# A change to a kernel

A Trainium2 kernel in raw Bass. Each change is traced through the code before it is run; then its result is given, and at the end why.

## The inputs

From the reference program:

~~~python
D_MODEL = 2048
BATCH = 1
SEQ = 256
DEPTH = 2
CHUNK = 64
N_A = DEPTH // 2
N_B = DEPTH - N_A
POOL_WINDOWS = (2, 4, 8, 16)
N_POOL_GROUPS = len(POOL_WINDOWS)
POOL_GC = D_MODEL // N_POOL_GROUPS
HEAD_DIM = 64
N_HEADS = D_MODEL // HEAD_DIM
KV_HEADS = N_HEADS // 8
GROUP = N_HEADS // KV_HEADS
WINDOW = 128
WIN_CHUNKS = WINDOW // CHUNK
ROT_DIM = HEAD_DIM // 4
ROPE_THETA = 500000.0
D_FF = ((8 * D_MODEL // 3 + 255) // 256) * 256
EPS = 1e-5
NEG = -1e30
kernel_name = "yoco_pool_swa_sink_hybrid"
_drawn_inputs = setup_inputs
def setup_inputs(seed: int = 0) -> dict:
    key = jax.random.key(seed)
    ks = jax.random.split(key, 16)
    f32 = jnp.float32
    D, F = D_MODEL, D_FF
    nrm = lambda k, shape, fan: jax.random.normal(k, shape, f32) * (fan ** -0.5)
    gain = lambda k, shape: 1.0 + 0.02 * jax.random.normal(k, shape, f32)
    return {
        "x": jax.random.normal(ks[0], (BATCH, SEQ, D), f32),
        "pool_norm": gain(ks[1], (N_A, D)),
        "pool_w": nrm(ks[2], (N_A, N_POOL_GROUPS, POOL_GC, POOL_GC), POOL_GC),
        "pool_b": 0.02 * jax.random.normal(ks[3], (N_A, N_POOL_GROUPS, POOL_GC), f32),
        "pool_scale": 0.5 + 0.1 * jax.random.normal(ks[4], (N_A, D), f32),
        "kv_norm": gain(ks[5], (D,)),
        "w_kv": nrm(ks[6], (D, 2 * KV_HEADS * HEAD_DIM), D),
        "attn_norm": gain(ks[7], (N_B, D)),
        "w_q": nrm(ks[8], (N_B, D, N_HEADS * HEAD_DIM), D),
        "sinks": jax.random.normal(ks[9], (N_B, N_HEADS), f32),
        "w_o": nrm(ks[10], (N_B, N_HEADS * HEAD_DIM, D), N_HEADS * HEAD_DIM),
        "ffn_norm": gain(ks[11], (DEPTH, D)),
        "w_gate": nrm(ks[12], (DEPTH, D, F), D),
        "w_up": nrm(ks[13], (DEPTH, D, F), D),
        "w_down": nrm(ks[14], (DEPTH, F, D), F),
        "final_norm": gain(ks[15], (D,)),
    }
def setup_inputs(seed=0):
    import zlib
    import numpy as np
    out = dict(_drawn_inputs(seed))
    spreads = {}
    factors = {'pool_norm': 5.41,
     'pool_b': 4.382,
     'kv_norm': 8.0,
     'attn_norm': 8.0,
     'sinks': 8.0,
     'ffn_norm': 2.925,
     'final_norm': 2.751}
    for name, (base, spread) in spreads.items():
        noise = np.random.default_rng([zlib.crc32(name.encode()), seed]).standard_normal(out[name].shape)
        drawn = base * np.exp(spread * noise) if base else spread * noise
        out[name] = __import__('jax').numpy.asarray(drawn.astype(out[name].dtype))
    for name, factor in factors.items():
        out[name] = (out[name] * factor).astype(out[name].dtype)
    return out
~~~

## The kernel

This version passes the check below. Parts that the changes do not touch are left out, as marked.

~~~python
from contextlib import ExitStack
import numpy as np
import concourse.bass as bass
from concourse import mybir
F32 = mybir.dt.float32
F32R = mybir.dt.float32r
ALU = mybir.AluOpType
ACT = mybir.ActivationFunctionType
AX_X = mybir.AxisListType.X
P = 128
D = 2048
S = 256
F = 5632
C = 512
T = S // P
KD = D // P
# ... lines 17 to 20 left out
CHUNK = 64
NCH = S // CHUNK
DH = 64
GROUPS = 4
HPG = 8
PAIRS = HPG // 2
ROT = DH // 4
# ... lines 28 to 36 left out
    for k0, a, b in loads:
        out += [(k0, a, 0), (k0 + a, b, a * C)]
    return out
UNITS_D = units_of(LOADS_D)
UNITS_F = units_of(LOADS_F)
UD, UF = len(UNITS_D), len(UNITS_F)
LAP_POOL = 0
LAP_GU = [1, 44]
LAP_DOWN = [23, 66]
LAP_KV = 35
LAP_Q = 36
LAP_O = 40
JOB_GU = [4, 39]
JOB_DOWN = [26, 61]
JOB_KV = 30
# ... lines 52 to 63 stand in the diff
G_POOL, G_FFN0, G_FFN1, G_KV, G_ATTN = range(5)
def trunk(nc, x, pool_w, pool_rows, w_kv, w_q, w_o, w_gate, w_up, w_down, final_norm,
          gain_cols, sink_rows, bands, rope, out):
    def rows(w):
# ... lines 68 to 75 left out
    with ExitStack() as ctx:
        top = [(nc.sbuf_base + 31) // 32 * 32]
        def at(name, shape, dt, offset):
            return nc.alloc_sbuf_tensor_at(name, shape, dt, offset=offset)
# ... lines 80 to 87 left out
        xT_hi, o_xhi = place("xT_hi", [P, KD, S], F32R)
        xT_lo, o_xlo = place("xT_lo", [P, KD, S], F32R)
# ... lines 90 to 95 left out
        ident, _ = place("ident", [P, P], F32)
# ... lines 97 to 105 left out
        mx, _ = place("mx", [P, 2, PAIRS], F32)
# ... lines 107 to 111 left out
        rden, _ = place("rden", [P, 2, PAIRS], F32)
        pT_hi, pT_lo = hT_hi[:, 0:KD, :], hT_lo[:, 0:KD, :]
        oT_hi, oT_lo = hT_hi[:, 0:KD, :], hT_lo[:, 0:KD, :]
        free_hi, free_lo = o_hi + 4 * KD * S, o_lo + 4 * KD * S
        xb = at("xb", [P, T, D], F32, free_hi)
        scale_b = at("scale_b", [P, D], F32, free_hi + 4 * T * D)
        bias_b = at("bias_b", [P, D], F32, free_lo)
        band = at("band", [P, len(WINDOWS), BANDW + P], F32, free_lo + 4 * D)
        band_r = at("band_r", [P, len(WINDOWS), BANDW + P], F32, free_lo + 4 * (D + 1088))
        vecs = at("vecs", [NBLK, 2, C], F32, o_hi)
        bprod = at("bprod", [NBLK, C], F32, o_hi + 4 * 2 * C)
        vec_r = at("vec_r", [NBLK, 2, 2, C], F32R, o_hi + 4 * 4 * C)
        pick = at("pick", [NBLK, NBLK, P], F32, free_lo + 4 * (D + 2 * 1088 + T * C))
# ... lines 125 to 136 stand in the diff
        xsq0 = at("xsq0", [P, D], F32, o_xlo)
        xsq1 = at("xsq1", [P, D], F32, o_xhi)
        hsq = at("hsq", [P, T, C], F32, top_ysc)
        gfin = at("gfin", [P, D], F32, o_xlo)
        res = at("res", [P, T, D], F32, o_xhi)
        assert top[0] <= nc.sbuf_usable_end, top[0] - nc.sbuf_usable_end
        acc = ctx.enter_context(nc.psum_tensor("acc", [P, 8, C], F32))
        BIAS_BANK = (4, 5, 2, 3)
        TURN, WORK = 4, 6
        def sem(name):
            return ctx.enter_context(nc.semaphore(name))
# ... lines 148 to 151 left out
        job_out = sem("job_out")
        t_full = [sem(f"t_full{b}") for b in range(2)]
        t_hi = [sem(f"t_hi{b}") for b in range(2)]
        t_free = [sem(f"t_free{b}") for b in range(2)]
# ... lines 156 to 179 left out
        mix_free = sem("mix_free")
        ysc_done = sem("ysc_done")
        rope_step = sem("rope_step")
        kv_ready = sem("kv_ready")
        q_ready = sem("q_ready")
        s_full = sem("s_full")
        stat = sem("stat")
        sinkd_ready = sem("sinkd_ready")
        p_exp = sem("p_exp")
        den_step = sem("den_step")
        p_norm = sem("p_norm")
        tile0_done = sem("tile0_done")
        last_step = sem("last_step")
# ... lines 193 to 195 left out
        def pair_bank(pair, t):
            return acc[:, bass.ds(2 * pair + t, 1), :].rearrange("p a n -> p (a n)")
        block = ctx.enter_context(nc.Block())
        @block.sync
        def _(sp):
            for t in range(T):
                for half in range(2):
                    cols = slice(half * D // 2, (half + 1) * D // 2)
                    sp.dma_start(h[:, t, cols], x_v[:, t, cols]).then_inc(x_in[2 * t + half], 16)
            sp.dma_start(band[:, :, :], bands).then_inc(band_in, 16)
            sp.dma_start(gains[:, :, :], gain_cols).then_inc(gains_in, 16)
            def load(lap, i, w, k0, tiles, col):
# ... lines 208 to 211 left out
                sp.dma_start(raw[:, slot, 0:tiles * C].rearrange("p (k n) -> p k n", k=tiles),
                             w[:, k0:k0 + tiles, bass.ds(col, C)]).then_inc(raw_in[slot], 16)
# ... lines 214 to 234 left out
            for n in range(0, 16, 2):
                job, i = O_FIRST[n]
# ... lines 237 to 251 left out
        def _(ac):
            def round_hi(lap, i, tiles, off, gain=None, k0=0):
                if i % 2 == 0:
                    ac.wait_ge(raw_in[(i // 2) % RING], 16 * (lap + i // 8 + 1))
                used = 8 * lap + i - RING + 1
                if not isinstance(used, int) or used > 0:
                    ac.wait_ge(unit_used, used)
                slot = raw[:, (i // 2) % RING, off:off + tiles * C]
                if gain is None:
                    nc.scalar.activation(w_hi[:, i % RING, 0:tiles * C], slot, ACT.Copy).then_inc(hi_ready, 1)
                    return
                for kk in range(tiles):
                    last = nc.scalar.activation(w_hi[:, i % RING, kk * C:(kk + 1) * C],
                                                slot[:, kk * C:(kk + 1) * C], ACT.Copy,
                                                scale=gains[:, gain, k0 + kk:k0 + kk + 1])
                last.then_inc(hi_ready, 1)
            def turn_hi(fill, dst, k, gain=None):
                for b in range(2):
                    ac.wait_ge(t_full[b], fill + 1)
# ... lines 271 to 274 left out
                    else:
                        for a in range(2):
                            kk = k + 2 * b + a
# ... lines 278 to 280 left out
            def mix_hi_part(g):
                for b in range(2):
                    ac.wait_ge(mix_full, 2 * g + b + 1)
                    for a in range(2):
                        kk = 4 * g + 2 * b + a
# ... lines 286 to 288 left out
            def squares(job, c, blk):
                ac.wait_ge(job_out, job + 1)
                for t in range(T):
                    if not isinstance(blk, int) or blk + t > 0:
                        ac.wait_ge(sq_done, 2 * blk + t)
                    else:
                        ac.wait_ge(warm, 1)
                    nc.scalar.activation(sqdump[:, :], hblk[:, t, :], ACT.Square,
                                         accum_out=sumsq[:, t, bass.ds(c, 1)]).then_inc(sq_done, 1)
            def root(n, t=None):
                cols = slice(0, T) if t is None else slice(t, t + 1)
                ac.wait_ge(total_ready, n + 1)
                nc.scalar.activation(rms[:, cols], total[:, cols], ACT.Sqrt, bias=eps[:, :],
                                     scale=1.0 / D).then_inc(rms_ready, 1)
            def gate_out(l, j):
                job = JOB_GU[l] + 2 * j
                ac.wait_ge(unit_used, 8 * (LAP_GU[l] + 2 * j) + UD)
                if isinstance(j, int):
                    ac.wait_ge(r_ready, 2 + 2 * l)
                    ac.wait_ge(h_stored, [4, 12][l])
                for t in range(T):
                    last = nc.scalar.activation(act[:, t, :], acc[:, 2 * (JOB_GU[l] % 2) + t, :], ACT.Silu,
                                                scale=r[:, t:t + 1])
                last.then_inc(job_out, 1)
            nc.scalar.dma_start(vecs[:, :, :], pool_rows).then_inc(scale_in, 16)
            ac.wait_ge(consts_ready, 1)
            nc.scalar.activation(sqdump[:, 0:1], eps[:, :], ACT.Sqrt).then_inc(warm, 1)
            ac.wait_ge(ident_ready, 2)
            nc.scalar.activation(pick_r[:, :, :], pick[:, :, :], ACT.Copy).then_inc(pick_ready, 1)
            ac.wait_ge(scale_in, 16)
            nc.scalar.activation(vec_r[:, 0, 0, :], vecs[:, 0, :], ACT.Copy).then_inc(vec_hi, 1)
            ac.wait_ge(bprod_ready, 1)
            nc.scalar.activation(vec_r[:, 1, 0, :], bprod[:, :], ACT.Copy).then_inc(vec_hi, 1)
            for t in range(T):
                ac.wait_ge(x_in[2 * t], 16)
# ... lines 324 to 326 left out
            for c in range(NBLK):
                ac.wait_ge(spread, c + 1)
                nc.scalar.activation(scale_b[:, c * C:(c + 1) * C], acc[:, c, :], ACT.Copy).then_inc(scale_ready, 1)
            def bias_out(c):
                ac.wait_ge(spread, NBLK + c + 1)
                nc.scalar.activation(bias_b[:, c * C:(c + 1) * C], acc[:, BIAS_BANK[c], :],
                                     ACT.Copy).then_inc(bias_ready, 1)
            ac.wait_ge(gains_in, 16)
# ... lines 335 to 346 left out
            def gate_up(l, j, first):
                lap = LAP_GU[l] + 2 * j
# ... lines 349 to 368 left out
            def down(l, b, first):
                lap = LAP_DOWN[l] + 3 * b
                for i, (k0, tiles, off) in enumerate(UNITS_F):
# ... lines 372 to 376 left out
                    if not first and i == 5:
                        if l == 0:
                            turn_hi(FILL_DOWN + b - 1, xT_hi, 4 * b - 4)
                        squares(JOB_DOWN[l] + b - 1, b - 1, BLK_DOWN[l] + b - 1)
            gate_up(0, 0, True)
            with ac.Fori(1, NFB) as j:
                gate_up(0, j, False)
            down(0, 0, True)
            with ac.Fori(1, NBLK) as b:
                down(0, b, False)
            def exps(item):
                g, n = item // NCH, item % NCH
                keys = CHUNK if n == 0 else 2 * CHUNK
                e = n % 2
# ... lines 391 to 401 stand in the diff
            def q_out(job, dst):
                pair = job % 2
                for t in range(T):
# ... lines 405 to 433 stand in the diff
                    exps(NCH * g + 1)
                if s == 6:
                    prob_turn(g, 0)
                    exps(NCH * g + 2)
                if s == 7:
                    o_hi_part(g, 0)
                    exps(NCH * g + 3)
# ... lines 441 to 444 left out
            for i, (k0, tiles, off) in enumerate(UNITS_D):
                round_hi(LAP_KV, i, tiles, off, G_KV, k0)
                if i == 5:
                    turn_hi(FILL_DOWN + 3, xT_hi, 12)
# ... lines 449 to 451 left out
            for g in range(GROUPS):
                for i, (k0, tiles, off) in enumerate(UNITS_D):
                    round_hi(LAP_Q + g, i, tiles, off, G_ATTN, k0)
                    if i == 2:
                        ac.wait_ge(unit_used, 8 * (LAP_Q + g))
                        if g == 0:
                            ac.wait_ge(r_ready, 3)
                            for half, t in ((0, 1), (1, 0)):
# ... lines 460 to 473 stand in the diff
                        attention_step(g - 2, i + 5)
                    if g >= 1 and i >= 5:
                        attention_step(g - 1, i - 3)
            for n, (job, i) in enumerate(O_FIRST):
                k0, tiles, off = UNITS_D[i]
# ... lines 479 to 485 stand in the diff
                if n >= 5:
                    attention_step(3, n - 3)
            for b in range(2, NBLK):
                for i, (k0, tiles, off) in enumerate(UNITS_D):
                    round_hi(LAP_O + b, i, tiles, off)
                    c = {(2, 3): 0, (2, 6): 1, (3, 5): 2}.get((b, i))
                    if c is not None:
                        turn_hi(FILL_O + c, xT_hi, 4 * c, G_FFN1)
                        squares(JOB_O + c, c, BLK_O + c)
            gate_up(1, 0, True)
            with ac.Fori(1, NFB) as j:
                gate_up(1, j, False)
            ac.wait_ge(sq_done, 2 * BLK_DOWN[1])
            nc.scalar.activation(sqdump[:, 0:1], eps[:, :], ACT.Sqrt).then_inc(warm, 1)
            ac.wait_ge(warm, 2)
# ... lines 501 to 503 left out
            ac.wait_ge(h_stored, 4 * NBLK - 1)
            for t in range(T):
                root(4 + t, t)
                ac.wait_ge(r_ready, 5 + t)
                nc.scalar.activation(res[:, t, 0:2 * C], h[:, t, 0:2 * C], ACT.Copy,
                                     scale=r[:, t:t + 1]).then_inc(res_ready, 1)
        @block.vector
        def _(ve):
            def split_lo(lap, i, tiles, off, gain=None, k0=0):
                ve.wait_ge(hi_ready, 8 * lap + i + 1)
# ... lines 514 to 529 left out
            def turn_lo(fill_hi, dst, hi, k, gain=None):
                for b in range(2):
# ... lines 532 to 540 left out
                    last.then_inc(t_free[b], 1)
# ... lines 542 to 547 left out
            def pool_out(g):
# ... lines 549 to 559 left out
                last.then_inc(job_out, 1)
            def hblk_free(blk, fill):
                if fill is not None:
                    ve.wait_ge(t_full[1], fill + 1)
                ve.wait_ge(sq_done, 2 * blk)
                ve.wait_ge(h_stored, blk)
            def residual_out(pair, c, used, blk, fill):
# ... lines 567 to 571 left out
                last.then_inc(job_out, 1)
# ... lines 573 to 578 left out
            def up_out(l, j):
                job = JOB_GU[l] + 2 * j + 1
                pair = (JOB_GU[l] + 1) % 2
                ve.wait_ge(unit_used, 8 * (LAP_GU[l] + 2 * j) + 2 * UD)
                ve.wait_ge(job_out, job)
# ... lines 584 to 587 left out
                last.then_inc(job_out, 1)
# ... lines 589 to 624 left out
            def gate_up(l, j, first):
                lap = LAP_GU[l] + 2 * j
# ... lines 627 to 650 left out
            def down(l, b, first):
                lap = LAP_DOWN[l] + 3 * b
                for i, (k0, tiles, off) in enumerate(UNITS_F):
# ... lines 654 to 658 left out
                    if not first and i == 2:
                        pair = (JOB_DOWN[l] + b - 1) % 2
                        residual_out(pair, b - 1, 8 * lap, BLK_DOWN[l] + b - 1,
                                     FILL_DOWN + b - 2 if l == 0 else None)
                    if not first and i == 5 and l == 0:
                        turn_lo(HI_DOWN + b - 1, xT_lo, xT_hi, 4 * b - 4)
# ... lines 665 to 669 left out
                down(0, b, False)
            def row_stats(item):
                g, n = item // NCH, item % NCH
                keys = CHUNK if n == 0 else 2 * CHUNK
# ... lines 674 to 680 stand in the diff
                                               in1=nsink[:, heads], op0=ALU.mult, op1=ALU.min).then_inc(stat, 1)
                ve.wait_ge(stat, 2 * item + 2)
                nc.vector.tensor_tensor(sinkd[:, e, :], sink[:, heads], nmax[:, e, :],
                                        ALU.add).then_inc(sinkd_ready, 1)
            def normalise(item):
                n = item % NCH
                keys = CHUNK if n == 0 else 2 * CHUNK
                e = n % 2
                ve.wait_ge(p_exp, item + 1)
                nc.vector.tensor_tensor(den[:, e, :], rsum[:, e, :], esink[:, e, :], ALU.add).then_inc(den_step, 1)
                ve.wait_ge(den_step, 2 * item + 1)
                nc.vector.reciprocal(rden[:, e, :], den[:, e, :]).then_inc(den_step, 1)
                ve.wait_ge(den_step, 2 * item + 2)
# ... lines 694 to 706 stand in the diff
                for e in range(2):
                    n = 2 * half + e
                    ve.wait_ge(t_hi[e], HI_G + 2 * g + half + 1)
                    cols = slice(n * CHUNK, (n + 1) * CHUNK)
                    nc.vector.tensor_tensor(oT_lo[:, PAIRS * g:PAIRS * (g + 1), cols],
                                            acc[:, TURN + e, 0:PAIRS * CHUNK].rearrange("p (a s) -> p a s", a=PAIRS),
# ... lines 713 to 722 stand in the diff
                if s == 5:
                    normalise(NCH * g)
                    row_stats(NCH * g + 2)
                    normalise(NCH * g + 1)
                if s == 6:
                    prob_turn(g, 0)
                    row_stats(NCH * g + 3)
                    normalise(NCH * g + 2)
                if s == 7:
                    o_lo_part(g, 0)
                    normalise(NCH * g + 3)
                if s == 8:
                    prob_turn(g, 1)
                if s == 9:
                    o_lo_part(g, 1)
            for i, (k0, tiles, off) in enumerate(UNITS_D):
# ... lines 739 to 741 left out
                if i == 5:
                    turn_lo(HI_DOWN + 3, xT_lo, xT_hi, 12)
                if i == 6:
                    sum_up(BLK_DOWN[0] + 3)
            for g in range(GROUPS):
                for i, (k0, tiles, off) in enumerate(UNITS_D):
                    split_lo(LAP_Q + g, i, tiles, off, G_ATTN, k0)
                    if g == 0 and i == 0:
# ... lines 750 to 756 stand in the diff
                        attention_step(g - 2, i + 5)
                    if g >= 1 and i >= 5:
                        attention_step(g - 1, i - 3)
            for n, (job, i) in enumerate(O_FIRST):
                k0, tiles, off = UNITS_D[i]
                split_lo(LAP_O, n, tiles, (n % 2) * 2 * C)
# ... lines 763 to 785 left out
            for t in range(T):
# ... lines 787 to 801 left out
                ve.wait_ge(r_ready, 5 + t)
                ve.wait_ge(last_step, 3 * t + 3)
                nc.vector.tensor_scalar(res[:, t, 3 * C:], hblk[:, t, :], r[:, t:t + 1], None, ALU.mult)
                nc.vector.tensor_scalar(res[:, t, 2 * C:3 * C], h[:, t, 2 * C:3 * C], r[:, t:t + 1], None,
                                        ALU.mult).then_inc(res_ready1, 1)
        @block.tensor
        def _(te):
            def product(lap, i, at_hi, at_lo, k0, tiles, pair, first, last_unit, tokens=range(T)):
                te.wait_ge(unit_ready, 8 * lap + i + 1)
                w = i % RING
                for kk in range(tiles):
                    k = k0 + kk
                    cols = slice(kk * C, (kk + 1) * C)
                    for t in tokens:
                        tok = slice(t * P, (t + 1) * P)
                        dst = pair_bank(pair, t)
                        end = last_unit and kk == tiles - 1
                        nc.tensor.matmul(dst, at_hi[:, k, tok], w_hi[:, w, cols], start=first and kk == 0, stop=False)
                        nc.tensor.matmul(dst, at_hi[:, k, tok], w_lo[:, w, cols], start=False, stop=False)
                        last = nc.tensor.matmul(dst, at_lo[:, k, tok], w_hi[:, w, cols], start=False, stop=end)
                if T - 1 in tokens:
                    last.then_inc(unit_used, 1)
                return last
            def pair_free(job):
                if not isinstance(job, int) or job >= 2:
                    te.wait_ge(job_out, job - 1)
            def turn(src, fill):
                for b in range(2):
                    if not isinstance(fill, int) or fill > 0:
                        te.wait_ge(t_free[b], fill)
                    for a in range(2):
                        for t in range(T):
                            last = nc.tensor.transpose(acc[:, TURN + b, a * S + t * P:a * S + (t + 1) * P],
                                                       src[:, t, (2 * b + a) * P:(2 * b + a + 1) * P], ident[:, :])
                    last.then_inc(t_full[b], 1)
# ... lines 837 to 875 left out
            te.wait_ge(job_out, 1)
# ... lines 877 to 879 left out
            te.wait_ge(job_out, 2)
            turn(hblk, FILL_POOL + 1)
            pool_job(3)
            te.wait_ge(job_out, 3)
            turn(hblk, FILL_POOL + 2)
            def gate_up(l, j, first):
                lap = LAP_GU[l] + 2 * j
                for m in range(2):
                    job = JOB_GU[l] + 2 * j + m
                    pair_free(job)
                    for u, (k0, tiles, _) in enumerate(UNITS_D):
                        if first and m == 0 and u % 2 == 0:
                            te.wait_ge(t_free[1], [FILL_POOL, FILL_O][l] + u // 2 + 1)
                        product(lap, UD * m + u, xT_hi, xT_lo, k0, tiles, (JOB_GU[l] + m) % 2, u == 0, u == UD - 1)
                        if m == 0 and u == 2:
                            te.wait_ge(job_out, JOB_GU[l] + 2 * j)
# ... lines 896 to 899 left out
            def down(l, b, first):
                job = JOB_DOWN[l] + b
                pair_free(job)
                if first:
                    te.wait_ge(t_free[1], FILL_ACT[l] + NFB - 1)
                for u, (k0, tiles, _) in enumerate(UNITS_F):
                    if first and k0 + tiles > KF - 4:
                        te.wait_ge(t_free[1], FILL_ACT[l] + NFB)
                    product(LAP_DOWN[l] + 3 * b, u, hT_hi, hT_lo, k0, tiles, job % 2, u == 0, u == UF - 1)
                    if u == 2 and first:
                        te.wait_ge(job_out, job)
                        turn(act, FILL_ACT[l] + NFB - 1)
                    if u == 2 and not first and l == 0:
                        te.wait_ge(job_out, job)
# ... lines 914 to 920 left out
            pair_free(JOB_KV)
            for u, (k0, tiles, _) in enumerate(UNITS_D):
                if u % 2 == 0:
                    te.wait_ge(t_free[1], FILL_DOWN + u // 2 + 1)
                product(LAP_KV, u, xT_hi, xT_lo, k0, tiles, JOB_KV % 2, u == 0, u == UD - 1)
                if u == 2:
# ... lines 927 to 956 stand in the diff
                    last.then_inc(t_full[e], 1)
            def values(g, half):
# ... lines 959 to 971 stand in the diff
                if s == 2:
                    te.wait_ge(q_ready, g + 1)
                    q_turn(g, 0)
                if s == 3:
# ... lines 976 to 982 stand in the diff
                    scores(g, 2)
                if s == 6:
                    scores(g, 3)
                    prob_turn(g, 0)
                if s == 7:
                    values(g, 0)
                if s == 8:
                    prob_turn(g, 1)
                if s == 9:
                    values(g, 1)
            for g in range(GROUPS):
                pair_free(JOB_Q + g)
                for u, (k0, tiles, _) in enumerate(UNITS_D):
                    product(LAP_Q + g, u, xT_hi, xT_lo, k0, tiles, (JOB_Q + g) % 2, u == 0, u == UD - 1)
                    if g == 0 and u == 3:
                        te.wait_ge(kv_ready, 1)
# ... lines 999 to 1006 stand in the diff
                    if g >= 1 and u >= 2:
                        attention_step(g - 1, u)
            for n, (job, u) in enumerate(O_FIRST):
# ... lines 1010 to 1020 stand in the diff
                    attention_step(2, n + 8)
                elif n < 10:
                    attention_step(3, n)
            for b in range(2, NBLK):
                pair_free(JOB_O + b)
                for u, (k0, tiles, _) in enumerate(UNITS_D):
                    product(LAP_O + b, u, oT_hi, oT_lo, k0, tiles, (JOB_O + b) % 2, u == 0, u == UD - 1)
                    c = {(2, 0): 0, (2, 3): 1, (3, 2): 2}.get((b, u))
                    if c is not None:
                        te.wait_ge(job_out, JOB_O + c + 1)
                        turn(hblk, FILL_O + c)
# ... lines 1032 to 1047 left out
        def _(gp):
# ... lines 1049 to 1053 left out
            nc.gpsimd.memset(ident[:, :], 0.0).then_inc(ident_ready, 1)
# ... lines 1055 to 1059 left out
            for c in range(NBLK):
                cols = slice(c * C, (c + 1) * C)
# ... lines 1062 to 1067 left out
            def store(job, c):
                gp.wait_ge(job_out, job + 1)
# ... lines 1070 to 1075 left out
            def rotate(z, heads, n):
                half = ROT // 2
                for t in range(T):
                    zt = z[:, t, 0:heads * DH].rearrange("p (h d) -> p h d", h=heads)
                    cos = ropes[:, 0, t, :].unsqueeze(1).to_broadcast([P, heads, ROT])
                    sin = ropes[:, 1, t, :].unsqueeze(1).to_broadcast([P, heads, ROT])
                    a, b = rope_a[:, t, 0:heads, :], rope_b[:, t, 0:heads, :]
                    nc.gpsimd.tensor_tensor(a, zt[:, :, 0:ROT], cos, ALU.mult)
                    nc.gpsimd.tensor_tensor(b[:, :, 0:half], zt[:, :, half:ROT], sin[:, :, 0:half], ALU.mult)
                    last = nc.gpsimd.tensor_tensor(b[:, :, half:], zt[:, :, 0:half], sin[:, :, half:], ALU.mult)
                last.then_inc(rope_step, 1)
                gp.wait_ge(rope_step, n + 1)
                for t in range(T):
                    zt = z[:, t, 0:heads * DH].rearrange("p (h d) -> p h d", h=heads)
                    last = nc.gpsimd.tensor_tensor(zt[:, :, 0:ROT], rope_a[:, t, 0:heads, :],
# ... lines 1091 to 1097 stand in the diff
            with gp.Fori(0, NBLK) as b:
                store(JOB_O + b, b)
            gp.wait_ge(gfin_in, 16)
            with gp.Fori(0, NBLK - 1) as b:
                gp.wait_ge(job_out, JOB_DOWN[1] + b + 1)
                nc.gpsimd.tensor_tensor(h[:, :, bass.ds(b * C, C)], hblk[:, :, :],
                                        gfin[:, bass.ds(b * C, C)].unsqueeze(1).to_broadcast([P, T, C]),
                                        ALU.mult).then_inc(h_stored, 1)
def band_matrices():
    m = np.zeros((P, len(WINDOWS), BANDW + P), np.float32)
    for g, w in enumerate(WINDOWS):
        for t in range(P):
# ... lines 1110 to 1113 left out
            m[t, g, t] -= np.float32(1)
            m[t, g, BANDW + t] -= np.float32(1)
    return m
def rope_tables():
    half = ROT // 2
    inv = np.float32(THETA) ** (-np.arange(half, dtype=np.float32) * np.float32(2.0) / np.float32(ROT))
    ang = (np.arange(S, dtype=np.float32)[:, None] * inv.astype(np.float32)[None, :]).astype(np.float32)
    cos, sin = np.cos(ang.astype(np.float64)), np.sin(ang.astype(np.float64))
    both = np.stack([np.concatenate([cos, cos], 1), np.concatenate([-sin, sin], 1)]).astype(np.float32)
    return np.ascontiguousarray(both.reshape(2, T, P, ROT).transpose(2, 0, 1, 3))
def kernel(x, pool_norm, pool_w, pool_b, pool_scale, kv_norm, w_kv, attn_norm, w_q, sinks, w_o,
           ffn_norm, w_gate, w_up, w_down, final_norm):
# ... lines 1126 to 1132 stand in the diff
        "w_kv": w_kv, "w_q": w_q, "w_o": w_o, "w_gate": w_gate, "w_up": w_up, "w_down": w_down,
        "final_norm": np.asarray(final_norm).reshape(1, D),
        "gain_cols": np.stack([np.asarray(g).reshape(KD, P).T for g in gains], axis=1),
        "sink_rows": np.repeat(by_head, CHUNK, axis=0),
        "bands": band_matrices(), "rope": rope_tables(),
    }
    arrays = {n + "_in": np.ascontiguousarray(a) for n, a in arrays.items()}
# ... lines 1140 to 1146 left out
~~~

## The check

Each version is built for the chip and then run in the instruction-level simulator with its race detector on. The run must end, and the outputs must be finite and agree with the reference within bounds. A version can fail by a data race, a semaphore race, a deadlock, NaN or inf, wrong values, a read of memory that it has not written, or a refusal by the build. The simulator fills memory that was never written with NaN and refuses most reads of bytes that still belong to an earlier tile. The race detector takes semaphore waits and drains, with what follows from them, as order. Queue order serves between TensorE's matmuls and transposes, except in the row-tile case below; on another engine it does not order a compute instruction's write after an earlier compute instruction's read, whatever the distance. It also counts as data races, when nothing orders them, two engines on one PSUM bank and 32-partition quadrant, reads included; two matmuls from different row tiles of one tiling mode into one bank and quadrant; and two Pool instructions in which different Q7 cores both read or both write the same 16 partitions, the cores being counted from each operand's start partition. A wait on an engine's compute instruction covers its earlier compute instructions. Most reads of SBUF or PSUM bytes last written under another tensor's name are refused, padding included.

## Change 1, to the kernel above

~~~diff
--- before.py
+++ after.py
@@ -52,12 +52,13 @@
 JOB_Q = 31
 JOB_O = 35
 FILL_POOL, HI_POOL = 0, 0
-FILL_ACT, HI_ACT = [4, 48], [4, 31]
+FILL_ACT, HI_ACT = [4, 44], [4, 31]
 FILL_DOWN, HI_DOWN = 15, 15
 FILL_K = 19
 FILL_G = 20
 HI_G = 19
-FILL_O, HI_O = 44, 27
+FILL_Q = 5
+FILL_O, HI_O = FILL_G + GROUPS * FILL_Q, 27
 BLK_DOWN = [4, 12]
 BLK_O = 8
 O_FIRST = [(0, i) for i in range(6)] + [(1, i) for i in range(6)] + [(0, 6), (0, 7), (1, 6), (1, 7)]
@@ -125,12 +126,13 @@
         pick_r = at("pick_r", [NBLK, NBLK, P], F32R, free_lo + 4 * (D + 2 * 1088 + T * C + NBLK * P))
         top_ysc = free_lo + 4 * (D + 2 * 1088)
         ysc = at("ysc", [P, T, C], F32, free_lo + 4 * (D + 2 * 1088))
-        kv = at("kv", [P, T, C], F32, free_hi)
+        kk = at("kk", [P, T, C], F32, free_hi)
+        vv = at("vv", [P, T, GROUPS * DH], F32, free_hi + 4 * 5120)
         q = at("q", [P, T, C], F32, free_hi + 4 * 1024)
         rope_a = at("rope_a", [P, T, HPG, ROT], F32, free_hi + 4 * 2048)
         rope_b = at("rope_b", [P, T, HPG, ROT], F32, free_hi + 4 * 2304)
-        kT = at("kT", [DH, GROUPS, 3, 2 * CHUNK], F32, free_hi + 4 * 2560)
-        qT = at("qT", [DH, NCH, HPG, CHUNK], F32, free_hi + 4 * 4096)
+        kT = at("kT", [2 * DH, GROUPS, 3, 2 * CHUNK], F32, free_hi + 4 * 2560)
+        qT = at("qT", [2 * DH, NCH, PAIRS, CHUNK], F32, free_hi + 4 * 4096)
         prob = at("prob", [P, 2, PAIRS, 2 * CHUNK], F32, free_lo)
         probT = at("probT", [P, 2, PAIRS, P], F32, free_lo + 4 * 1024)
         v_mid = at("v_mid", [P, GROUPS * DH], F32, free_lo + 4 * 2048)
@@ -391,11 +393,12 @@
                 ac.wait_ge(sinkd_ready, item + 1)
                 if item >= 2:
                     before, half = (item - 2) // NCH, ((item - 2) % NCH) // 2
-                    ac.wait_ge(t_full[e], FILL_G + 6 * before + 2 + 2 * half + 1)
+                    ac.wait_ge(t_full[e], FILL_G + FILL_Q * before + 1 + 2 * half + 1)
                 nc.scalar.activation(esink[:, e, :], sinkd[:, e, :], ACT.Exp)
                 for j in range(PAIRS):
+                    col = (2 * e + j % 2) * P
                     last = nc.scalar.activation(prob[:, e, j, 0:keys],
-                                                acc[:, WORK + e, j * P:j * P + keys], ACT.Exp,
+                                                acc[:, WORK + j // 2, col:col + keys], ACT.Exp,
                                                 bias=nmax[:, e, j:j + 1], scale=SCALE,
                                                 accum_out=rsum[:, e, j:j + 1])
                 last.then_inc(p_exp, 1)
@@ -405,29 +408,37 @@
                     last = nc.scalar.activation(dst[:, t, :], acc[:, 2 * pair + t, :], ACT.Copy,
                                                 scale=r[:, t:t + 1])
                 last.then_inc(job_out, 1)
-            def q_turn(g, t):
-                ac.wait_ge(t_full[0], FILL_G + 6 * g + t + 1)
+            def kv_out(job):
+                pair = job % 2
+                for t in range(T):
+                    k_heads = acc[:, 2 * pair + t, 0:GROUPS * DH].rearrange("p (g d) -> p g d", g=GROUPS)
+                    nc.scalar.activation(kk[:, t, :].rearrange("p (g a d) -> p g a d", g=GROUPS, a=2),
+                                         k_heads.unsqueeze(2).to_broadcast([P, GROUPS, 2, DH]), ACT.Copy,
+                                         scale=r[:, t:t + 1])
+                    last = nc.scalar.activation(vv[:, t, :], acc[:, 2 * pair + t, GROUPS * DH:], ACT.Copy,
+                                                scale=r[:, t:t + 1])
+                last.then_inc(job_out, 1)
+            def q_turn(g):
+                ac.wait_ge(t_full[0], FILL_G + FILL_Q * g + 1)
                 nc.scalar.activation(
-                    qT[:, 2 * t:2 * t + 2, 0:4, :].rearrange("d n h s -> d h n s"),
-                    acc[0:DH, TURN, :].rearrange("d (h n s) -> d h n s", h=4, n=2),
+                    qT[:, 0:2, :, :].rearrange("d n i s -> d i n s"),
+                    acc[:, TURN, :].rearrange("d (i n s) -> d i n s", i=PAIRS, n=2),
                     ACT.Copy).then_inc(t_free[0], 1)
             def prob_turn(g, half):
                 keys = CHUNK if half == 0 else P
-                ac.wait_ge(t_full[0], FILL_G + 6 * g + 2 + 2 * half + 1)
+                ac.wait_ge(t_full[0], FILL_G + FILL_Q * g + 1 + 2 * half + 1)
                 nc.scalar.activation(probT[0:keys, 0, :, :].rearrange("k a s -> k (a s)"),
                                      acc[0:keys, TURN, :], ACT.Copy).then_inc(t_free[0], 1)
             def o_hi_part(g, half):
                 for e in range(2):
                     n = 2 * half + e
-                    ac.wait_ge(t_full[e], FILL_G + 6 * g + 3 + 2 * half + 1)
+                    ac.wait_ge(t_full[e], FILL_G + FILL_Q * g + 2 + 2 * half + 1)
                     nc.scalar.activation(oT_hi[:, PAIRS * g:PAIRS * (g + 1), n * CHUNK:(n + 1) * CHUNK],
                                          acc[:, TURN + e, 0:PAIRS * CHUNK].rearrange("p (a s) -> p a s", a=PAIRS),
                                          ACT.Copy).then_inc(t_hi[e], 1)
             def attention_step(g, s):
                 if s == 2:
-                    q_turn(g, 0)
-                if s == 3:
-                    q_turn(g, 1)
+                    q_turn(g)
                 if s == 4:
                     exps(NCH * g)
                 if s == 5:
@@ -460,14 +471,14 @@
                                 tok = slice(half * CHUNK, (half + 1) * CHUNK)
                                 nc.scalar.activation(v_mid[tok, :], acc[tok, 2 * (JOB_KV % 2) + t, GROUPS * DH:],
                                                      ACT.Copy, scale=r[tok, t:t + 1])
-                            q_out(JOB_KV, kv)
+                            kv_out(JOB_KV)
                         else:
                             if g >= 2:
-                                ac.wait_ge(t_full[1], FILL_G + 6 * (g - 2) + 2)
+                                ac.wait_ge(t_full[1], FILL_G + FILL_Q * (g - 2) + 1)
                             q_out(JOB_Q + g - 1, q)
                     if g == 0 and i == 6:
                         ac.wait_ge(t_full[0], FILL_K + 1)
-                        kT0 = acc[0:DH, TURN, :].rearrange("d (g s) -> d g s", g=GROUPS)
+                        kT0 = acc[:, TURN, :].rearrange("d (g s) -> d g s", g=GROUPS)
                         nc.scalar.activation(kT[:, :, 0, :], kT0, ACT.Copy)
                         nc.scalar.activation(kT[:, :, 1, CHUNK:], kT0[:, :, CHUNK:], ACT.Copy).then_inc(t_free[0], 1)
                     if g >= 2 and i < 5:
@@ -479,7 +490,7 @@
                 round_hi(LAP_O, n, tiles, (n % 2) * 2 * C)
                 if n == 2:
                     ac.wait_ge(unit_used, 8 * LAP_O)
-                    ac.wait_ge(t_full[1], FILL_G + 6 * 2 + 2)
+                    ac.wait_ge(t_full[1], FILL_G + FILL_Q * 2 + 1)
                     q_out(JOB_Q + 3, q)
                 if n < 5:
                     attention_step(2, n + 5)
@@ -674,7 +685,8 @@
                 e = n % 2
                 heads = slice(PAIRS * g, PAIRS * (g + 1))
                 ve.wait_ge(s_full, item + 1)
-                nc.vector.reduce_max(mx[:, e, :], acc[:, WORK + e, :].rearrange("p (a k) -> p a k", a=PAIRS)[:, :, 0:keys],
+                both = acc[:, WORK:WORK + 2, 2 * e * P:2 * (e + 1) * P].rearrange("p r (a k) -> p r a k", a=2)
+                nc.vector.reduce_max(mx[:, e, :].rearrange("p (r a) -> p r a", r=2), both[:, :, :, 0:keys],
                                      AX_X).then_inc(stat, 1)
                 ve.wait_ge(stat, 2 * item + 1)
                 nc.vector.scalar_tensor_tensor(out=nmax[:, e, :], in0=mx[:, e, :], scalar=-SCALE,
@@ -694,13 +706,13 @@
                 nc.vector.tensor_tensor(prob[:, e, :, 0:keys], prob[:, e, :, 0:keys],
                                         rden[:, e, :].unsqueeze(2).to_broadcast([P, PAIRS, keys]),
                                         ALU.mult).then_inc(p_norm, 1)
-            def q_turn(g, t):
-                ve.wait_ge(t_full[1], FILL_G + 6 * g + t + 1)
+            def q_turn(g):
+                ve.wait_ge(t_full[1], FILL_G + FILL_Q * g + 1)
                 nc.vector.tensor_copy(
-                    qT[:, 2 * t:2 * t + 2, 4:8, :].rearrange("d n h s -> d h n s"),
-                    acc[0:DH, TURN + 1, :].rearrange("d (h n s) -> d h n s", h=4, n=2)).then_inc(t_free[1], 1)
+                    qT[:, 2:4, :, :].rearrange("d n i s -> d i n s"),
+                    acc[:, TURN + 1, :].rearrange("d (i n s) -> d i n s", i=PAIRS, n=2)).then_inc(t_free[1], 1)
             def prob_turn(g, half):
-                ve.wait_ge(t_full[1], FILL_G + 6 * g + 2 + 2 * half + 1)
+                ve.wait_ge(t_full[1], FILL_G + FILL_Q * g + 1 + 2 * half + 1)
                 nc.vector.tensor_copy(probT[:, 1, :, :].rearrange("k a s -> k (a s)"),
                                       acc[:, TURN + 1, :]).then_inc(t_free[1], 1)
             def o_lo_part(g, half):
@@ -713,10 +725,8 @@
                                             oT_hi[:, PAIRS * g:PAIRS * (g + 1), cols].bitcast(F32),
                                             ALU.subtract).then_inc(t_free[e], 1)
             def attention_step(g, s):
-                if s == 2:
-                    q_turn(g, 0)
                 if s == 3:
-                    q_turn(g, 1)
+                    q_turn(g)
                 if s == 4:
                     row_stats(NCH * g)
                     row_stats(NCH * g + 1)
@@ -750,7 +760,7 @@
                         invert(2)
                     if g == 0 and i == 6:
                         ve.wait_ge(t_full[1], FILL_K + 1)
-                        kT1 = acc[0:DH, TURN + 1, :].rearrange("d (g s) -> d g s", g=GROUPS)
+                        kT1 = acc[:, TURN + 1, :].rearrange("d (g s) -> d g s", g=GROUPS)
                         nc.vector.tensor_copy(kT[:, :, 2, :], kT1)
                         nc.vector.tensor_copy(kT[:, :, 1, 0:CHUNK], kT1[:, :, 0:CHUNK]).then_inc(t_free[1], 1)
                     if g >= 2 and i < 5:
@@ -927,30 +937,31 @@
                     te.wait_ge(job_out, JOB_KV)
                     turn(hblk, FILL_DOWN + 3)
             def q_turn(g, t):
-                for b in range(2):
-                    te.wait_ge(t_free[b], FILL_G + 6 * g + t)
-                    for a in range(4):
-                        head = 4 * b + a
-                        last = nc.tensor.transpose(acc[0:DH, TURN + b, a * P:(a + 1) * P],
-                                                   q[:, t, head * DH:(head + 1) * DH], ident[:, :])
-                    last.then_inc(t_full[b], 1)
+                te.wait_ge(t_free[t], FILL_G + FILL_Q * g)
+                for i in range(PAIRS):
+                    last = nc.tensor.transpose(acc[:, TURN + t, i * P:(i + 1) * P],
+                                               q[:, t, i * P:(i + 1) * P], ident[:, :])
+                last.then_inc(t_full[t], 1)
             def scores(g, n):
                 item, e = NCH * g + n, n % 2
                 keys = CHUNK if n == 0 else 2 * CHUNK
                 window = max(n - 1, 0)
                 if item >= 2:
                     te.wait_ge(p_exp, item - 1)
-                for j in range(PAIRS):
-                    last = nc.tensor.matmul(acc[:, WORK + e, j * P:j * P + keys],
-                                            qT[:, n, 2 * j:2 * j + 2, :].rearrange("d h s -> d (h s)"),
-                                            kT[:, g, window, 0:keys], start=True, stop=True)
+                for a in range(2):
+                    for rg in range(2):
+                        half_rows = slice(rg * DH, (rg + 1) * DH)
+                        col = (2 * e + a) * P
+                        last = nc.tensor.matmul(acc[:, WORK + rg, col:col + keys],
+                                                qT[half_rows, n, 2 * a:2 * a + 2, :].rearrange("d i s -> d (i s)"),
+                                                kT[half_rows, g, window, 0:keys], start=True, stop=True)
                 last.then_inc(s_full, 1)
             def prob_turn(g, half):
                 for e in range(2):
                     n = 2 * half + e
                     keys = CHUNK if n == 0 else 2 * CHUNK
                     te.wait_ge(p_norm, NCH * g + n + 1)
-                    te.wait_ge(t_free[e], FILL_G + 6 * g + 2 + 2 * half)
+                    te.wait_ge(t_free[e], FILL_G + FILL_Q * g + 1 + 2 * half)
                     for j in range(PAIRS):
                         last = nc.tensor.transpose(acc[0:keys, TURN + e, j * P:(j + 1) * P],
                                                    prob[:, e, j, 0:keys], ident[:, :])
@@ -959,13 +970,12 @@
                 for e in range(2):
                     n = 2 * half + e
                     keys = CHUNK if n == 0 else 2 * CHUNK
-                    te.wait_ge(t_free[e], FILL_G + 6 * g + 3 + 2 * half)
+                    te.wait_ge(t_free[e], FILL_G + FILL_Q * g + 2 + 2 * half)
                     cols = slice(g * DH, (g + 1) * DH)
-                    vcols = slice((GROUPS + g) * DH, (GROUPS + g + 1) * DH)
-                    v = [kv[0:CHUNK, 0, vcols], kv[:, 0, vcols], v_mid[:, cols], kv[:, 1, vcols]][n]
-                    for hh in range(2):
-                        last = nc.tensor.matmul(acc[hh * DH:(hh + 1) * DH, TURN + e, 0:PAIRS * CHUNK], v,
-                                                probT[0:keys, e, :, hh * CHUNK:(hh + 1) * CHUNK],
+                    v = [vv[0:CHUNK, 0, cols], vv[:, 0, cols], v_mid[:, cols], vv[:, 1, cols]][n]
+                    for rg in range(2):
+                        last = nc.tensor.matmul(acc[rg * DH:(rg + 1) * DH, TURN + e, 0:PAIRS * CHUNK], v,
+                                                probT[0:keys, e, 2 * rg:2 * rg + 2, :].rearrange("k a s -> k (a s)"),
                                                 start=True, stop=True)
                     last.then_inc(t_full[e], 1)
             def attention_step(g, s):
@@ -976,7 +986,7 @@
                     q_turn(g, 1)
                 if s == 4:
                     for b in range(2):
-                        te.wait_ge(t_free[b], FILL_G + 6 * g + 2)
+                        te.wait_ge(t_free[b], FILL_G + FILL_Q * g + 1)
                     scores(g, 0)
                     scores(g, 1)
                 if s == 5:
@@ -999,8 +1009,8 @@
                         for t in range(T):
                             te.wait_ge(t_free[t], FILL_K)
                             for a in range(GROUPS):
-                                last = nc.tensor.transpose(acc[0:DH, TURN + t, a * P:(a + 1) * P],
-                                                           kv[:, t, a * DH:(a + 1) * DH], ident[:, :])
+                                last = nc.tensor.transpose(acc[:, TURN + t, a * P:(a + 1) * P],
+                                                           kk[:, t, a * P:(a + 1) * P], ident[:, :])
                             last.then_inc(t_full[t], 1)
                     if g >= 2 and u < 2:
                         attention_step(g - 2, u + 8)
@@ -1010,11 +1020,11 @@
                 if u == 0:
                     pair_free(JOB_O + job)
                 if n == 0:
-                    te.wait_ge(t_free[1], FILL_G + 6 * 1 + 6)
+                    te.wait_ge(t_free[1], FILL_G + FILL_Q * 2)
                 if u == 4 and job == 0:
-                    te.wait_ge(t_free[1], FILL_G + 6 * 2 + 6)
+                    te.wait_ge(t_free[1], FILL_G + FILL_Q * 3)
                 if n == 12:
-                    te.wait_ge(t_free[1], FILL_G + 6 * 3 + 6)
+                    te.wait_ge(t_free[1], FILL_G + FILL_Q * 4)
                 k0, tiles, _ = UNITS_D[u]
                 product(LAP_O, n, oT_hi, oT_lo, k0, tiles, (JOB_O + job) % 2, u == 0, u == UD - 1)
                 if n < 2:
@@ -1091,7 +1101,7 @@
                                                    rope_b[:, t, 0:heads, :], ALU.add)
                 return last
             gp.wait_ge(job_out, JOB_KV + 1)
-            rotate(kv, GROUPS, 0).then_inc(kv_ready, 1)
+            rotate(kk, HPG, 0).then_inc(kv_ready, 1)
             for g in range(GROUPS):
                 gp.wait_ge(job_out, JOB_Q + g + 1)
                 rotate(q, HPG, g + 1).then_inc(q_ready, 1)
@@ -1126,7 +1136,7 @@
     import concourse.bacc as bacc
     from concourse.bass_utils import run_bass_kernel_spmd
     gains = [pool_norm[0], ffn_norm[0], ffn_norm[1], kv_norm, attn_norm[0]]
-    by_head = np.asarray(sinks).reshape(GROUPS * PAIRS, 2).T
+    by_head = np.asarray(sinks).reshape(GROUPS, 2, 2, 2).transpose(2, 0, 3, 1).reshape(2, GROUPS * PAIRS)
     arrays = {
         "x": x, "pool_w": pool_w,
         "pool_rows": np.stack([np.asarray(v).reshape(NBLK, C) for v in (pool_scale, pool_b)], axis=1),
~~~

### Trace

1. The diff, hunk by hunk.
 - Constants: `FILL_Q = 5`, `FILL_O` becomes 20 + 4*5 = 40, `FILL_ACT[1]` becomes 44.
 - Buffers: `kv` is split into `kk` (duplicated K heads) and `vv` (word 5120 of `free_hi`). `kT` and `qT` go to 128 partitions, and `qT` holds pairs.
 - ACT `exps`: reads bank `WORK + j // 2` at `col = (2 * e + j % 2) * P`.
 - ACT `kv_out`, `q_turn`, `prob_turn`, `o_hi_part`: new fill counts, one q turn per group.
 - ACT q_out waits and kT copies: new counts, 128 partitions.
 - DVE `row_stats`: reads banks `WORK:WORK + 2` in one instruction.
 - DVE `q_turn`, `prob_turn`, kT copies: as on ACT.
 - PE `q_turn`: full 128x128 transposes, buffer t for token tile t.
 - PE `scores`: K=64 row tiles rg=0,1 into bank `WORK + rg`.
 - PE `prob_turn`, `values`, K transposes, O waits: counts and layouts.
 - Pool: `rotate(kk, HPG, 0)`. Host: `by_head` permuted.

2. Fill counts. Per group each of `t_free[0]` and `t_free[1]` gets one q turn, two prob turns and two o parts, which is 5. PE `q_turn(g, t)` waits for 20+5g, `prob_turn` for 20+5g+1 and +3, `values` for +2 and +4. For g=0 that is 20; 21, 23; 22, 24. Group 3 ends at 40 = `FILL_O`. The old `FILL_O` was 44 with `FILL_ACT[1]` 48, a gap of 4; the new gap is 44-40 = 4. `FILL_G + FILL_Q * 2` = 30 is the end of group 1, as the old 26+6 = 32 was. The counts close.

3. Space, in words from `free_hi`: `kk` 0..1024, `q` 1024..2048, `rope_a` 2048..2304, `rope_b` 2304..2560, `kT` 2560 + 4*3*128 = 4096, `qT` 4096 + 4*4*64 = 5120, `vv` 5120 + 2*256 = 5632. The old `qT` ended at 6144, so nothing grows outward or overlaps. `kk` and `vv` are written by `kv_out` before `job_out` rises, and Pool waits `JOB_KV + 1`. PE reads `vv` only after `kv_ready`, which follows that wait. First writers exist under the right names.

4. Is the K duplication legal and right? `k_heads.unsqueeze(2).to_broadcast([P, GROUPS, 2, DH])` has three free dims, as does the output. A ScalarE source with step 0 reads each element twice and lands in SBUF. The transpose of `kk[:, t, a * P:(a + 1) * P]` gives group a's K on partitions 0-63 and again on 64-127. `rotate` with 8 heads fits `rope_a[:, t, 0:8, :]`. Closed.

5. Head mapping. `qT[half_rows, n, 2a:2a+2]` with rg picks heads 2*(2a+hh)+rg, where hh is the half of the output partitions. `exps` index j reads bank rg=j//2, block a=j%2. The host reshape (g, a, hh, rg), transposed to (hh, g, rg, a), gives column 4g+2rg+a = 4g+j, which matches. `row_stats` writes `mx` as (r a), the same order. `values` for rg takes j=2rg and 2rg+1, columns (a, hh, s), so column block 2a+hh is the pair and partitions rg*64 are the parity. That equals head 2*pair+rg at its place in `oT`. The values would be right.

6. Two row tiles into one bank? In `scores`, rg=0 (partitions 0-63) writes bank 6 only and rg=1 (64-127) writes bank 7 only, for every a and every item. The Trainium skill's PSUM page forbids different row tiles in one bank and quadrant at once; `acc[:, WORK + rg, col:col + keys]` keeps them apart. `start=True` on each clears only has_written bits, and each product is a single matmul, so no partial sum is lost. Operands `qT` and `kT` share the same start partition. Closed.

7. Does the completion count cover both row tiles? `last` is the matmul a=1, rg=1. The tensor-engine page states matmuls complete in program order, and the check says that a wait covers earlier ones. So `s_full` covers the whole item.

8. Do the other engines still stay out of banks 6 and 7 while PE writes them? Before, item n used bank `WORK + e` alone, so items 0 and 1 were in separate banks. Now item 0 (e=0) uses columns 0..255 of banks 6 and 7, and item 1 (e=1) uses columns 256..511 of the same two banks. All outputs span partitions 0-127, so every quadrant is shared.
 PE at s=4, g=0: `scores(g, 0)` raises `s_full` to 1, then `scores(g, 1)` starts. Its only gate is `if item >= 2: te.wait_ge(p_exp, item - 1)`, and item is 1, so there is no wait.
 DVE at s=4: `row_stats(0)` does `ve.wait_ge(s_full, item + 1)`, value 1, then reads `both = acc[:, WORK:WORK + 2, ...]`. The four matmuls of item 1 write banks 6 and 7 with nothing ordering them against this `reduce_max`. Disjoint columns do not help: the PSUM page says that a different address in the same bank and quadrant still collides.

9. Could an earlier wait on PE order it indirectly? The waits in s=4 are `te.wait_ge(t_free[b], FILL_G + FILL_Q * g + 1)`, raised by the q copies. DVE's `q_turn` precedes `row_stats(0)` on its queue, so its signal covers nothing later. No path runs from `row_stats(0)` to the matmuls of item 1. In the other direction `s_full >= 1` does not include item 1. The pair is unordered on every schedule.

10. The remaining pairs. ACT `exps(0)` waits `sinkd_ready` 1 and reads banks 6 and 7, while DVE `row_stats(1)` waits only `s_full` 2 and reads both banks too; read against read counts. `scores(g, 2)` waits `p_exp` 1, so it may write during `exps(1)`, which reads the same banks. For middle groups, item 4 waits `p_exp` 3, which leaves `exps(3)` uncovered except through other waits. The old parity of banks made each of these safe.

11. Weighing. Counts, space, K/V layout, head order, row tiling and sinks all hold. The fault is the move from one bank per item parity to both banks per item, with waits still two items deep. It is met first at `scores(0, 1)` against `row_stats(0)`, in group 0, before any output, and no value error precedes it. The forecast is a PSUM bank conflict reported as a data race.

Verdict before the run: it fails with a data race (chance of passing: 3 in 100).

### Result

The version failed with a data race.

~~~text
PsumBankConflict: PSUM bank conflict (core 0): DVE READ(acc) and the earlier PE WRITE(acc) both use PSUM bank 6, partitions 0-31, and nothing orders them: the earlier instruction is PE instruction #3739 and engine DVE is only synchronized with PE instructions through #3736.
Prior Instruction I-5087 :  PE Matmult out=[dt.float32@acc_set+3456:[[4096, 128], [1, 128]]] in=[dt.float32@kT_93_set:[[1536, 64], [1, 128]], dt.float32@qT_94_set+384:[[1024, 64], [1, 128]]] start_tensor_calc=True stop_tensor_calc=True tile_size=(64, 128) tile_position=(0, 0) 
Current Instruction I-2577 : DVE TensorReduce wait:S[s_full]>=1 out=[dt.float32@mx_70_set:[[8, 128], [1, 4]]] in=[dt.float32@acc_set+3072:[[4096, 128], [512, 2], [128, 2], [1, 64]]] op=AluOpType.max axis=AxisListType.X  update:S[stat]++1
~~~

## Trying a fix

Steps 8 and 9 found it: `s_full` 1 covers DVE only through #3736; PE #3739, column 384 of bank 6, is item 1's `a=1, rg=0`. Each item owns banks 6 and 7, so `scores` must wait for the previous item's `exps`, which follows its `reduce_max`.

~~~diff
--- before.py
+++ after.py
@@ -947,6 +947,6 @@
                 keys = CHUNK if n == 0 else 2 * CHUNK
                 window = max(n - 1, 0)
-                if item >= 2:
-                    te.wait_ge(p_exp, item - 1)
+                if item >= 1:
+                    te.wait_ge(p_exp, item)
                 for a in range(2):
                     for rg in range(2):
@@ -993,6 +993,6 @@
                     scores(g, 2)
                 if s == 6:
+                    prob_turn(g, 0)
                     scores(g, 3)
-                    prob_turn(g, 0)
                 if s == 7:
                     values(g, 0)
~~~

Scores, maxima and exponentials now follow item by item, including across groups. The tighter wait alone would deadlock: `scores(g, 3)` needs `exps` of item 2, which waits in `t_full[0]` for `prob_turn(g, 0)`. Moving that turn first breaks the cycle; its `p_norm` inputs need only items 0 to 2 scored. Fill counts and space are unchanged. The left-out unit waits, likely with a ring of 4, and a hidden second fault are the remaining risks. Chance of passing: 85 in 100.

The patched version passed the check.

The pass confirms that waiting for the previous item's `exps` orders both banks, and that the reordered step 6 ends; no run tested either hunk alone, and the patched version was not run on a chip. It cures the fault and keeps the row tiles. It gives up the overlap of one item's matmuls with the previous item's maxima and exponentials. The value of `RING` and some of the unit waits stand in left-out lines, so that they form no cycle with the new wait rests on the run alone.

## Why change 1 failed

The deciding rule is in the check and in the Trainium skill's PSUM page: two engines on one bank and quadrant need an order, disjoint columns included. By that page, accesses that overlap in time raise `PSUM_COLLISION` and mostly corrupt the read, so a chip is exposed too. Before the change, `WORK + e` put neighbouring items in different banks, and the wait two items deep covered the reuse of each.

The trace in hindsight. Steps 8 and 9 decided it, and both hold.

Step 10's further pairs were not reported by any run: `exps(0)` against `row_stats(1)`, and `scores(g, 2)` against `exps(1)`. Both stand by the printed waits. In the patched version `scores` awaits `p_exp` at `item`: `row_stats(1)` then follows `exps(0)` through `s_full`, and item 2 follows `exps(1)`.

The doubt there about `exps(3)` closes in the failing code already: PE waits `p_norm` at 4 in `prob_turn(0, 1)` before item 4.

The patched version keeps the fill counts, the space, `kk`, `vv`, the head order and the row tiles, which supports steps 2 to 7.

To carry over. When a change moves data so that successive items share PSUM banks that were split by item parity, recheck each writer and reader wait by bank and 32-partition quadrant rather than by column. A two-items-deep wait is enough by itself only while neighbouring items share no bank and quadrant; where they do, something else must order their accesses from different engines. After tightening such a wait, follow each queue's program order again: a step that the awaited work depends on must stand before the wait.
